# A change to a kernel

A Trainium2 kernel in raw Bass. Each change is traced through the code before it is run; then its result is given, and at the end why.

## The inputs

From the reference program:

~~~python
D_MODEL = 1024
BATCH = 1
SEQ = 256
DEPTH = 2
GRID_W = 64
CTX_LEN = 256
RET_HEADS = 4
RET_DK = 128
RET_DV = 256
RET_CHUNK = 128
RET_GAMMA_EXP0 = 5
NA_HEADS = 8
NA_DH = 64
NA_KH_MAX = 8
NA_KW = 16
FOU_GROUPS = 4
FOU_DG = 128
N_BRANCH = 3
D_FF = 2816
ROPE_BASE = 10000.0
LN_EPS = 1e-6
RET_QK_W = RET_HEADS * RET_DK
RET_V_W = RET_HEADS * RET_DV
NA_W = NA_HEADS * NA_DH
FOU_W = FOU_GROUPS * FOU_DG
SPLIT_SIZES = (RET_QK_W, RET_QK_W, RET_V_W, RET_V_W, NA_W, NA_W, NA_W, FOU_W, N_BRANCH * D_MODEL)
SPLIT_POINTS = tuple(sum(SPLIT_SIZES[:i + 1]) for i in range(len(SPLIT_SIZES) - 1))
D_IN = sum(SPLIT_SIZES)
DEEPNORM_ALPHA = (2 * DEPTH) ** 0.25
DEEPNORM_BETA = (8 * DEPTH) ** -0.25
kernel_name = 'hybrid_retention_natten_fnet_prefix_trunk'
~~~

The reference program's inputs, by name, type and shape:

~~~text
x: float32 [1, 256, 1024]
c: float32 [1, 1024]
ctx: float32 [1, 256, 1024]
c_ctx: float32 [1024]
ada_w: float32 [2, 1024, 9216]
ada_b: float32 [2, 9216]
ln_w: float32 [2, 3, 1024]
ln_b: float32 [2, 3, 1024]
ffa_w1: float32 [2, 1024, 2816]
ffa_w3: float32 [2, 1024, 2816]
ffa_w2: float32 [2, 2816, 1024]
mix_w_in: float32 [2, 1024, 8192]
ret_decay_logit: float32 [2, 2, 4]
ret_gn_w: float32 [2, 1024]
ret_gn_b: float32 [2, 1024]
ret_w_out: float32 [2, 1024, 1024]
na_rpb: float32 [2, 8, 15, 31]
na_w_out: float32 [2, 512, 1024]
fou_w_out: float32 [2, 512, 1024]
mix_w_o: float32 [2, 1024, 1024]
ffb_w1: float32 [2, 1024, 2816]
ffb_w3: float32 [2, 1024, 2816]
ffb_w2: float32 [2, 2816, 1024]
~~~

## The kernel

This version passes the check below. Parts that the changes do not touch are left out, as marked.

~~~python
import itertools
from contextlib import ExitStack
import concourse.bass as bass
from concourse import mybir
F32 = mybir.dt.float32
F32R = mybir.dt.float32r
ALU = mybir.AluOpType
ACT = mybir.ActivationFunctionType
AXX = mybir.AxisListType.X
P = 128
D = 1024
KD = D // P
# ... lines 13 to 33 left out
SUBS = 3 * DEPTH
AR = 2
# ... lines 36 to 54 left out
def plan():
    at, u = {}, 0
    def put(name, n):
        nonlocal u
        at[name] = u
# ... lines 60 to 73 left out
    at["end"] = u
    return at
def trunk(nc, io, out):
# ... lines 77 to 79 left out
    with ctx:
        def sem(name):
            return ctx.enter_context(nc.semaphore(name))
        def sb(name, shape, dt=F32, scope=ctx):
            return scope.enter_context(nc.sbuf_tensor(name, shape, dt))
        ps = ctx.enter_context(nc.psum_tensor("ps", [P, 8, 512], F32))
        adaT = sb("adaT", [P, DEPTH, 72])
        modT = sb("modT", [P, 2, 2, KD, 2])
        ident = sb("ident", [P, P])
# ... lines 89 to 97 left out
        c2 = sb("c2", [P, 2, KD])
        st = sb("st", [P, 2, 2, 12])
# ... lines 100 to 106 left out
        x = sb("x_res", [P, NT, D])
# ... lines 108 to 112 left out
        araw = sb("araw", [P, AR, D])
        acc = sb("acc", [P, 2, D])
        gateB = sb("gateB", [P, 2, D])
        gbias = sb("gbias", [P, D])
        crow = gbias[0:KD, 0:2 * P].rearrange("k (a p) -> k a p", a=2)
        class Scope(ExitStack):
            tag = ""
        with Scope() as s:
            lnw, lnb = sb("lnw", [P, D], scope=s), sb("lnb", [P, D], scope=s)
            tA, tB = sb("tA", [P, 2, D], scope=s), sb("tB", [P, 2, D], scope=s)
            adarow = tA[0:72, 1, 0:2 * P].rearrange("p (l c) -> p l c", l=DEPTH)
            pad = tA[0:NH * RPB_R, 0, 0:DEPTH * TAB].rearrange("p (l c) -> p l c", l=DEPTH)
        with Scope() as s:
            rv = sb("rv", [P, NT, RH * DV], scope=s)
            dist = sb("dist", [P, 4, 2, SEQ], scope=s)
        with Scope() as s:
            fu = sb("fu", [P, FG, TOK], scope=s)
            fA = sb("fA", [P, 2, 2, 2 * P], scope=s)
        with Scope() as s:
            nk = sb("nk", [P, 4, TOK], scope=s)
            nv = sb("nv", [P, NT, NH, P], scope=s)
        with Scope() as s:
            oh = sb("oh", [P, KD, TOK], F32R, scope=s)
            sg = sb("sg", [P, 3, TOK], scope=s)
        sb("low", [P, 6, D])
        with Scope() as ffn:
            g = sb("g", [P, KF, TOK], scope=ffn)
# ... lines 140 to 146 stand in the diff
                kq = sb("kq", [P, 8, TOK], scope=s)
                dec = sb("dec", [P, 2, 4, SEQ], scope=s)
                dec2 = sb("dec2", [P, 2, SEQ], scope=s)
                rp = sb("rp", [P, 2, 4, SEQ], scope=s)
                rq2 = sb("rq2", [P, 2, 2, SEQ], scope=s)
                sb("before_dft", [P, 768], scope=s)
                dft_d = sb("dft_d", [P, 2 * P], scope=s)
                dft_n = sb("dft_n", [P, 2, 2, SEQ], scope=s)
            with Scope() as s:
                stage_m = (sb("stage_h_m", [P, KD, SEQ], F32R, scope=s), sb("stage_l_m", [P, KD, SEQ], F32R, scope=s))
                wo_x = sb("wo_x", [P, RING, 2, UN], F32R, scope=s)
            fh = sb("fh", [P, FG, TOK], F32R, scope=mix)
            fl = sb("fl", [P, FG, TOK], F32R, scope=mix)
            with Scope() as s:
                nq = sb("nq", [P, NH, TOK], scope=s)
            ah = sb("ah", [P, FG, TOK], F32R, scope=mix)
            al = sb("al", [P, FG, TOK], F32R, scope=mix)
            with Scope() as s:
                bias = sb("bias", [P, 4, LT, SEQ], scope=s)
                prob = sb("prob", [P, 4, TOK], scope=s)
                probT = sb("probT", [P, 2, TOK], scope=s)
            with Scope() as s:
                ol = sb("ol", [P, KD, TOK], F32R, scope=s)
# ... lines 170 to 175 left out
        shift_in, scale_in = [[sem(f"{n}{k}") for k in range(KD)] for n in ("shift_in", "scale_in")]
        scale_done = sem("scale_done")
        scale_copied, shift_turned, shift_taken, shift_ctx = [sem(n) for n in ("scale_copied", "shift_turned", "shift_taken", "shift_ctx")]
        lg_abs, lg_exp, lg_ready = sem("lg_abs"), sem("lg_exp"), sem("lg_ready")
        ada_loaded = [sem(f"ada_loaded{i}") for i in range(AR)]
        ada_step, adab_turned, adab_copied, adab_ready = [sem(n) for n in ("ada_step", "adab_turned", "adab_copied", "adab_ready")]
        gbias_in, first_mm, ada_mm, mod_taken, gate_ready, mods_ready = [sem(n) for n in ("gbias_in", "first_mm", "ada_mm", "mod_taken", "gate_ready", "mods_ready")]
# ... lines 183 to 297 left out
        MERGE_ADA = KD + 2
        MERGE_PACE = ((2, 2, 2, 0, 3, 3, 2, 0), (2, 2, 2, 2, 2, 2, 2, 0))
        MERGE_LOADS = ((0, 2, 2, 2, 2, 3, 2, 1), (0, 2, 2, 2, 2, 2, 2, 2))
        ada_ops = list(itertools.accumulate((chunk_streams(s, w) for i in range(-1, SUBS) for s, w in chunks(i) for _ in range(KD)),
                                            initial=0))
        def load_bias(queue, l, h):
            for r in range(ROWS):
                row = (l * NH + h) * RPB_R + 7 - r
                src = bass.AP(tab.tensor, offset=row * TAB, ap=[[1, GRID_W], [TAB, ROWS], [1, GRID_W]])
                part = (r % 2) * GRID_W
                queue.dma_start(bias[part:part + GRID_W, h % 4, r // 2, :].rearrange("p (r c) -> p r c", r=ROWS), src)\
                     .then_inc(bias_in[h % 4], 16)
        block = ctx.enter_context(nc.Block())
        @block.sync
        def _(sp):
            def unit(u, src):
                if u >= RING:
                    sp.wait_ge(w_split, u - RING + 1)
                s = u % RING
                k = src.shape[1]
                sp.dma_start(raw[:, s, :].rearrange("p (k n) -> p k n", k=k), src).then_inc(loaded[s], 16)
# ... lines 319 to 325 stand in the diff
            def gate_bias(i):
                if i:
                    sp.wait_ge(gate_ready, gate_halves(i))
                c = (i % 3 * 3 + 2) * D
                sp.dma_start(gbias[:], io["ada_b"][i // 3, c:c + D].partition_broadcast(P)).then_inc(gbias_in, 16)
            def rows(w, c0, n, k0=0, k1=KD):
                return w[k0 * P:k1 * P, bass.ds(c0, n)].rearrange("(k p) n -> p k n", p=P)
# ... lines 333 to 340 stand in the diff
                    sp.wait_ge(g_sum, 5 + 40 * (i // 3 + 1))
                elif i >= 1:
                    sp.wait_ge(x_ready, post0(i))
                sp.dma_start(lnw[:], io["ln_w"][i // 3, i % 3].partition_broadcast(P)).then_inc(ln_in, 16)
                sp.dma_start(lnb[:], io["ln_b"][i // 3, i % 3].partition_broadcast(P)).then_inc(ln_in, 16)
            def ffn(i):
                l, w = i // 3, "ffa" if i % 3 == 0 else "ffb"
                w1, w3, w2 = io[w + "_w1"][l], io[w + "_w3"][l], io[w + "_w2"][l]
                u = AT["w13", i]
                n_ada = KD * len(chunks(i))
                issued = 0
                pace = FFN_ADA if i + 1 < SUBS else LAST_ADA
                for q, (p, lo, hi) in enumerate(ffn_steps(i)):
                    unit(u + 2 * q, rows(w1, p * P, P))
                    upto = min(n_ada, sum(pace[:max(q - 4, 0)]) + AR)
                    for n in range(issued, upto):
                        ada_load(i, n)
                    issued = upto
                    unit(u + 2 * q + 1, rows(w3, p * P, P))
                    if i == 0 and q == 2:
                        for t in range(LT):
                            sp.dma_start(x[:, LT + t, :], io["ctx"][0, t * P:(t + 1) * P, :]).then_inc(ctx_in, 16)
# ... lines 363 to 370 left out
            def mixer(l):
                i = 3 * l + 1
                win = io["mix_w_in"][l]
# ... lines 374 to 377 left out
                for k in range(KD):
                    unit(AT["rv", l] + k, rows(win, C_RV, D, k, k + 1))
# ... lines 380 to 383 left out
                for n in range(AR):
# ... lines 385 to 388 left out
                for j in range(4):
                    unit(AT["nv", l] + j, rows(win, C_NV, 512, 2 * j, 2 * j + 2))
                    if j:
                        ada_load(i, AR + j - 1)
                for n in range(AR + 3, MERGE_ADA):
                    ada_load(i, n)
                for h in range(4, NH):
                    sp.wait_ge(n_max, n0[l] + len(n_items[l]) // 4 * (h // 2 - 2) + 3 + h % 2)
                    load_bias(sp, l, h)
                u = AT["merge", l]
                for mm in range(KD):
# ... lines 400 to 402 left out
                    unit(v + 1, rows(io["ret_w_out"][l], c, P))
                    unit(v + 2, rows(win, c + (C_GT + D), P))
                    unit(v + 3, rows(io["na_fou_w_out"][l], c, P))
                    for n in range(MERGE_LOADS[l][mm]):
                        ada_load(i, MERGE_ADA + sum(MERGE_LOADS[l][:mm]) + n)
                    unit(v + 4, rows(win, c + (C_GT + 2 * D), P))
                for q in range(KD):
                    unit(AT["wo", l] + q, rows(io["mix_w_o"][l], 0, D, q, q + 1))
# ... lines 411 to 415 left out
            sp.wait_ge(x_ready, post0(SUBS - 1) + 1)
            sp.dma_start(out[0, 0:P, :], x[:, 0, :]).then_inc(stored, 16)
            for h in range(2):
                sp.wait_ge(x_ready, post0(SUBS - 1) + 2 + h)
                sp.dma_start(out[0, P:2 * P, h * 512:(h + 1) * 512], x[:, 1, h * 512:(h + 1) * 512]).then_inc(stored, 16)
            sp.wait_ge(stored, 16 * 3)
        @block.scalar
        def _(act):
# ... lines 424 to 533 left out
            def tables(q):
                if HEAD <= q < HEAD + 4:
                    dst, name = ((swap, "k_swap"), (ropeC, "k_rope_c"), (ropeS, "k_rope_s"), (wmask, "k_wmask"))[q - HEAD]
                    act.dma_start(dst[:], io[name]).then_inc(const_in, 16)
                elif HEAD + 4 <= q < HEAD + 4 + DEPTH:
                    l = q - HEAD - 4
                    act.dma_start(gnw[:, l, :], io["ret_gn_w"][l].rearrange("(k p) -> p k", p=P), allow_slow_non_contiguous=True).then_inc(const_in, 16)
                    act.dma_start(gnb[:, l, :], io["ret_gn_b"][l].rearrange("(k p) -> p k", p=P), allow_slow_non_contiguous=True).then_inc(const_in, 16)
                elif q == HEAD + 4 + DEPTH:
                    act.dma_start(lgt[:], io["ret_decay_logit"].rearrange("l d h -> (l d h)").partition_broadcast(P)).then_inc(const_in, 16)
# ... lines 544 to 606 left out
            def mixer(l):
# ... lines 608 to 620 left out
                act.dma_start(dist[:], io["k_dist"]).then_inc(dist_in, 16)
                act.dma_start(dft_d[:], io["k_dft_d"]).then_inc(dft_in, 16)
                act.dma_start(dft_n[:], io["k_dft_n"]).then_inc(dft_in, 16)
# ... lines 624 to 684 left out
            act.sem_inc(g_sig, 3)
            act.dma_start(ident[:], io["k_ident"]).then_inc(ident_in, 16)
            for t in range(LT):
                act.dma_start(x[:, t, :], io["x"][0, t * P:(t + 1) * P, :]).then_inc(x_in, 16)
            act.wait_ge(c_turned, 2)
            A.activation(c2s, ps[:, 5, 0:2 * KD].rearrange("p (a k) -> p a k", a=2), ACT.Sigmoid).then_inc(c_sig, 1)
            for l in range(DEPTH):
                act.dma_start(adarow[:, l, :], io["ada_b"][l].rearrange("(r c) -> r c", c=P)).then_inc(adab_in, 16)
            act.wait_ge(pad_zero, 1)
            for l in range(DEPTH):
                act.dma_start(pad[:, l, 48:48 + RPB_C], io["na_rpb"][l].rearrange("h r c -> (h r) c")).then_inc(pad_in, 16)
# ... lines 696 to 704 left out
        @block.gpsimd
        def _(pool):
# ... lines 707 to 712 left out
            def rstd(which, i, t, done):
                m = mv[:, which, t]
                if not eps_vec(which, i, t):
                    link(G.tensor_scalar(m[:, 1:2], m[:, 1:2], EPS, None, ALU.add))
                ins = G.tensor_tensor(m[:, 2:3], m[:, 1:2], nhalf[:, 0:1], ALU.pow)
                if which == 0 or (i, t) in VEC_TILES:
                    ins.then_inc(done, 1)
                    return
                link(ins)
                link(G.tensor_tensor(m[:, 3:4], m[:, 0:1], m[:, 2:3], ALU.mult))
                G.tensor_scalar(m[:, 3:4], m[:, 3:4], -1.0, None, ALU.mult).then_inc(done, 1)
# ... lines 724 to 737 left out
            for l in range(DEPTH):
# ... lines 739 to 751 left out
                for h in range(NH):
                    pool.wait_ge(bias_in[h % 4], 16 * ROWS * (l * NH // 4 + h // 4 + 1))
                    b = bias[:, h % 4].rearrange("p q (r c) -> p (q r) c", c=GRID_W)
                    G.tensor_tensor(b, b, wmask[:].unsqueeze(1).broadcast_to([P, LT * ROWS, GRID_W]), ALU.add)\
# ... lines 756 to 758 left out
        @block.vector
        def _(dve):
# ... lines 761 to 765 left out
                dve.wait_ge(dve_step, steps[0])
            def f(ap):
                return ap.bitcast(F32)
            def split(u):
                if u >= END:
                    return
                dve.wait_ge(w_rounded, u + 1)
                s = u % RING
                high, low = w_home(u)
                V.tensor_tensor(low, raw[:, s, :], f(high), ALU.subtract).then_inc(w_split, 1)
            def ada(i, n):
                s, w = chunks(i)[n // KD]
                kt, m = n % KD, ada0(i) + n
                dve.wait_ge(ada_loaded[m % AR], 16 * ((m - KD) // AR + 1))
                for st in range(chunk_streams(s, w)):
                    c = c2[:, st, kt:kt + 1]
                    if kt == 0:
                        if m:
                            dve.wait_ge(ada_mm, ada_sums(i) + (0, gate_halves(i + 1) - gate_halves(i), gate_halves(i + 1) - gate_halves(i) + mod_sums(i))[n // KD])
                        ins = V.tensor_scalar(acc[:, st], araw[:, m % AR], c, None, ALU.mult)
                    else:
# ... lines 787 to 802 stand in the diff
                    dve.wait_ge(ada_mm, ada_sums(i) + 2 * st + h + 1)
                    w = slice(h * 512, (h + 1) * 512)
                    V.scalar_tensor_tensor(out=gateB[:, st, w], in0=ps[:, banks[h], :], scalar=float(DV), in1=gbias[:, w], op0=ALU.mult,
                                           op1=ALU.add).then_inc(gate_ready, 1)
            def take_mods(s, w, bank, scale):
                ns = htiles(s) // LT
                c = s % 3 * 3 * KD + w * KD
                y = ps[:, bank, w * 2 * KD:(w + 1) * 2 * KD].rearrange("p (k s) -> p k s", k=KD)
                b = adaT[:, s // 3, c:c + KD].unsqueeze(2).broadcast_to([P, KD, ns])
                V.scalar_tensor_tensor(out=modT[:, s % 2, w, :, 0:ns], in0=y[:, :, 0:ns], scalar=scale, in1=b, op0=ALU.mult,
                                       op1=ALU.add).then_inc(mods_ready, 1)
            def turned_mods(i, w):
                t = i + 1
                ns = htiles(t) // LT
                c = t % 3 * 3 * KD + w * KD
                dve.wait_ge(ada_mm, ada_sums(i + 1) - 1 + w)
                for st in range(ns):
                    b0 = free_bank(i, st)
                    y = ps[:, b0:b0 + 2].rearrange("p a n -> p (a n)").rearrange("p (k n) -> p k n", k=KD)
                    ins = V.tensor_reduce(modT[:, t % 2, w, :, st], y, AXX, ALU.add)
                link(ins)
                m = modT[:, t % 2, w, :, 0:ns]
                b = adaT[:, t // 3, c:c + KD].unsqueeze(2).broadcast_to([P, KD, ns])
                V.tensor_tensor(m, m, b, ALU.add).then_inc(mods_ready, 1)
            def mixer_mods(i, w, st):
# ... lines 828 to 831 left out
                dve.wait_ge(ada_mm, ada_sums(i) + gate_halves(i + 1) - gate_halves(i) + w * ns + st + 1)
                y = ps[:, b0:b0 + 2].rearrange("p a n -> p (a n)").rearrange("p (k n) -> p k n", k=KD)
                V.tensor_reduce(modT[:, t % 2, w, :, st], y, AXX, ALU.add).then_inc(mod_taken, 1)
                if st == ns - 1:
# ... lines 836 to 838 left out
                    V.tensor_tensor(m, m, b, ALU.add).then_inc(mods_ready, 1)
            def stats(src, which, i, t, done):
# ... lines 841 to 843 left out
                moments(which, i, t, done)
            def moments(which, i, t, done):
                ins = V.bn_aggr(mv[:, which, t, 0:2], st[:, which, t % 2, 0:12])
                if eps_vec(which, i, t):
                    link(ins)
                    ins = V.tensor_scalar(mv[:, which, t, 1:2], mv[:, which, t, 1:2], EPS, None, ALU.add)
                ins.then_inc(done, 1)
            def residual_halves(i, t):
                k, a, b = i - 1, tA[:, t % 2], OUT_BANKS[i - 1][t]
                u, n = (AT["wo", k // 3], KD) if k % 3 == 1 else (AT["w2", k], KF)
                for h in range(2):
# ... lines 855 to 859 left out
                    link(V.scalar_tensor_tensor(out=a[:, w], in0=ps[:, b + h, :], scalar=1.0 if k % 3 == 1 else 0.5,
                                                in1=gateB[:, t // LT, w], op0=ALU.mult, op1=ALU.mult))
                    link(V.scalar_tensor_tensor(out=a[:, w], in0=x[:, t, w], scalar=ALPHA, in1=a[:, w], op0=ALU.mult, op1=ALU.add))
# ... lines 863 to 865 left out
            def normalise(i, t):
                dve.wait_ge(pre_rstd, pre0(i) + t + 1)
                dve.wait_ge(pre_norm, pre0(i) + t)
                V.tensor_scalar(tB[:, t % 2], x[:, t], mv[:, 1, t, 0:1], mv[:, 1, t, 2:3], ALU.subtract, ALU.mult).then_inc(pre_norm, 1)
            def modulate(i, t):
# ... lines 871 to 875 left out
                for k in range(KD):
                    ins = V.tensor_scalar(tB[:, t % 2, k * P:(k + 1) * P], y[:, k], modT[:, i % 2, 1, k, s:s + 1],
                                          modT[:, i % 2, 0, k, s:s + 1], ALU.mult, ALU.add)
                ins.then_inc(h_mod_vec, 1)
            def residual(i, t):
# ... lines 881 to 892 left out
                    dve.wait_ge(unit_done, u + n * (1 + t // LT))
                dve.wait_ge(gate_ready, gate_halves(i))
                link(V.scalar_tensor_tensor(out=a, in0=ps[:, b:b + 2].rearrange("p a n -> p (a n)"),
                                            scalar=1.0 if k % 3 == 1 else 0.5, in1=gateB[:, t // LT], op0=ALU.mult, op1=ALU.mult))
                link(V.scalar_tensor_tensor(out=a, in0=x[:, t], scalar=ALPHA, in1=a, op0=ALU.mult, op1=ALU.add))
                stats(a, 0, k, t, post_stat)
            def front(i, t):
                a = tA[:, t % 2]
                dve.wait_ge(post_stat, post0(i - 1) + t + 1)
                link(V.scalar_tensor_tensor(out=a, in0=a, scalar=mv[:, 0, t, 0:1], in1=lnw[:], op0=ALU.subtract, op1=ALU.mult))
                dve.wait_ge(post_rstd, post0(i - 1) + t + 1)
                n = 2 if i == SUBS and t == 1 else 1
                for h in range(n):
                    w = slice(h * D // n, (h + 1) * D // n)
                    V.scalar_tensor_tensor(out=x[:, t, w], in0=a[:, w], scalar=mv[:, 0, t, 2:3], in1=lnb[:, w], op0=ALU.mult,
                                           op1=ALU.add).then_inc(x_ready, 1)
                if i < SUBS and t < htiles(i):
                    dve.wait_ge(x_ready, post0(i - 1) + t + 1)
                    stats(x[:, t], 1, i, t, pre_stat)
            def rest(i, t):
                dve.wait_ge(h_hi, pre0(i) + t + 1)
# ... lines 914 to 927 stand in the diff
                for l in range(DEPTH):
# ... lines 929 to 935 stand in the diff
                modulate(0, 1)
                split(0)
                for t in range(LT):
# ... lines 939 to 948 stand in the diff
                dve.wait_ge(shift_taken, st + 1)
                V.tensor_tensor(m, m, adaT[:, 0, 0:KD], ALU.add).then_inc(shift_ctx if st else mods_ready, 1)
            def begin(i, u):
                if both(i - 1) and i % 3 != 2:
                    residual(i, 2)
                    for j in range(RING):
                        split(u + j)
                    return
                if not both(i - 1):
                    residual(i, 0)
                    residual_halves(i, 1)
                    front(i, 0)
                    front(i, 1)
                if i < SUBS and both(i - 1):
                    normalise(i, 1)
                    residual(i, 2)
                    modulate(i, 1)
                    rest(i, 0)
                    split(u)
                    rest(i, 1)
                    for j in range(1, RING):
# ... lines 970 to 1003 left out
                    if both(i):
                        k0 = q - n
                        if k0 == 4:
                            residual(i + 1, 0)
                        if k0 == 6:
                            residual(i + 1, 1)
                        if k0 == 8:
                            front(i + 1, 0)
                        if k0 == 10:
                            front(i + 1, 1)
                        if k0 == 16:
                            rest(i + 1, 0)
                        if k0 == 18:
                            rest(i + 1, 1)
            def ffn(i):
                u, m = AT["w13", i], ff0(i)
                B, steps = in_banks(i), ffn_steps(i)
                n_ada, n = KD * len(chunks(i)), 0
                pace, gate_step = (FFN_ADA, 12) if i + 1 < SUBS else (LAST_ADA, 9)
                for q, (p, lo, hi) in enumerate(steps):
                    v, j = u + 2 * q, q % 2
# ... lines 1025 to 1030 stand in the diff
                            stats(x[:, 1 + q], 1, 0, 1 + q, pre_stat)
                        if i and q == 0:
                            residual(i, 3)
                        if i and q in (1, 3):
                            front(i, 2 + q // 2)
                        if q == 4:
                            rest(i, 2)
                    if q >= len(steps) - TAIL:
                        stage(i, g, KF, q - (len(steps) - TAIL))
                    split(v + 4)
                    dve.wait_ge(ff_sig, m + q + 1)
                    V.tensor_tensor(sgb, sgb, ps[:, B[2 * j], lo:hi], ALU.mult).then_inc(ff_gate, 1)
                    if htiles(i) == NT and q == 6:
                        rest(i, 3)
                    split(v + 5)
                    dve.wait_ge(ff_gate, m + q + 1)
                    dve.wait_ge(unit_done, v + 2)
                    V.tensor_tensor(g[:, p, lo:hi], sgb, ps[:, B[2 * j + 1], lo:hi], ALU.mult).then_inc(ff_mul, 1)
                    if q == gate_step:
                        for st in range(streams(i)):
                            b0 = free_bank(i, st)
# ... lines 1052 to 1059 left out
            def decay_logs():
                dve.wait_ge(lg_exp, 1)
                link(V.tensor_scalar(small[:, 2], small[:, 1], 2.0, None, ALU.add))
                link(V.reciprocal(small[:, 3], small[:, 2]))
                link(V.tensor_tensor(small[:, 2], small[:, 1], small[:, 3], ALU.mult))
                link(V.tensor_tensor(small[:, 3], small[:, 2], small[:, 2], ALU.mult))
                link(V.tensor_scalar(small[:, 4], small[:, 3], 1.0 / 15, None, ALU.mult))
                for c in (13, 11, 9, 7, 5, 3):
                    link(V.scalar_tensor_tensor(out=small[:, 4], in0=small[:, 4], scalar=1.0 / c, in1=small[:, 3],
                                                op0=ALU.add, op1=ALU.mult))
                link(V.tensor_scalar(small[:, 4], small[:, 4], 1.0, -2.0, ALU.add, ALU.mult))
                link(V.tensor_tensor(small[:, 4], small[:, 4], small[:, 2], ALU.mult))
                V.scalar_tensor_tensor(out=small[:, 5], in0=lgt[:], scalar=0.0, in1=small[:, 4], op0=ALU.min,
                                       op1=ALU.add).then_inc(lg_ready, 1)
                dve.wait_ge(lg_ready, 1)
            def rope(l, j, k, bank):
                t = kq[:, k, 0:SEQ]
                dve.wait_ge(rope_mm, 8 * l + j + 1)
                V.tensor_tensor(rq2[:, j % 2, 0], ps[:, bank, 0:SEQ], ropeS[:], ALU.mult)
                link(V.tensor_tensor(t, t, ropeC[:], ALU.mult))
                V.tensor_tensor(t, t, rq2[:, j % 2, 0], ALU.add).then_inc(rope_done, 1)
            def dec_first(l, h):
                ff_, bb = 2 * l * RH + h, (2 * l + 1) * RH + h
                d = dec[:, h % 2, 0:2]
                link(V.tensor_scalar(d, dist[:, 0], small[:, 5, ff_:ff_ + 1], None, ALU.mult))
                V.scalar_tensor_tensor(out=d, in0=dist[:, 1], scalar=small[:, 5, bb:bb + 1], in1=d, op0=ALU.mult,
                                       op1=ALU.add).then_inc(dec_arg, 1)
# ... lines 1087 to 1090 left out
            def retention(l):
                items, b = r_items[l], r0[l]
                per = len(items) // RH
                def probs(t):
                    h, s = items[t]
                    if t % per == 0:
                        dve.wait_ge(dec_exp, RH * l + h + 1)
                        V.tensor_tensor(dec[:, h % 2, 2:4], dec[:, h % 2, 2:4], dec2[:], ALU.add).then_inc(dec_ready, 1)
# ... lines 1099 to 1104 left out
                    V.scalar_tensor_tensor(out=rp[:, t % 2, 0:n], in0=y, scalar=float(DK ** -0.5), in1=dec[:, h % 2, 0:n],
                                           op0=ALU.mult, op1=ALU.mult).then_inc(r_prob, 1)
                def variance(t):
                    dve.wait_ge(r_var, b + t + 1)
                    V.tensor_scalar(rve[:, t % 4], ps[:, 6, 0:LT], EPS, None, ALU.add).then_inc(r_vare, 1)
                def finish(t):
# ... lines 1111 to 1114 left out
                    for a in range(2):
                        k = 2 * h + a
                        ins = V.scalar_tensor_tensor(out=kq[:, 4 * a + h, w], in0=ps[:, 7, 0:SEQ], scalar=gnw[:, l, k:k + 1],
                                                     in1=kq[:, 4 * a + h, w], op0=ALU.mult, op1=ALU.mult)
                    ins.then_inc(r_taken, 1)
                    dve.wait_ge(r_taken, b + t + 1)
                    for a in range(2):
                        k = 2 * h + a
                        ins = V.scalar_tensor_tensor(out=rgz[:, k, w], in0=kq[:, 4 * a + h, w], scalar=gnb[:, l, k:k + 1],
                                                     in1=rgz[:, k, w], op0=ALU.add, op1=ALU.mult)
# ... lines 1125 to 1137 left out
            def attention(l, N):
                items, b = n_items[l], n0[l]
                per = len(items) // NH
                def invert(t):
# ... lines 1142 to 1144 left out
                    V.tensor_scalar(w, w, nmax[:, t % 3, 3:4], None, ALU.mult).then_inc(n_norm, 1)
                def maximum(t):
# ... lines 1147 to 1149 left out
                    if s == 0:
                        if q == 0:
                            dve.wait_ge(bias_masked, NH * l + h + 1)
                        link(V.tensor_tensor(y[:, 0:SEQ], y[:, 0:SEQ], bias[:, h % 4, q], ALU.add))
                    link(V.tensor_reduce(nmax[:, t % 3, 0:1], y[:, 0:key_n(items[t])], AXX, ALU.max))
                    V.tensor_scalar(nmax[:, t % 3, 1:2], nmax[:, t % 3, 0:1], -1.0, None, ALU.mult).then_inc(n_max, 1)
# ... lines 1156 to 1178 left out
            def mixer(l):
# ... lines 1180 to 1202 left out
                for p in range(4):
                    dve.wait_ge(rg_sig, 4 * l + p + 1)
                    w = rgz[:, 2 * p:2 * p + 2, 0:N]
                    V.tensor_tensor(w, w, rp[:, p % 2].rearrange("p a n -> p (a n)").rearrange("p (a n) -> p a n", a=2)[:, :, 0:N],
                                    ALU.mult).then_inc(rg_silu, 1)
# ... lines 1208 to 1211 left out
                for t in range(NT):
# ... lines 1213 to 1218 left out
                    link(V.tensor_reduce(m, y, AXX, ALU.add))
                    link(V.tensor_scalar(m, m, 1.0 / DV, None, ALU.mult))
# ... lines 1221 to 1251 left out
                for mm in range(KD):
                    v, q = u + 5 * mm, 5 + 40 * l + 5 * mm
                    z = rgz[:, mm, 0:N]
                    def gated(w, out, bank, uu):
                        dve.wait_ge(g_sig, 3 + 24 * l + 3 * mm + w + 1)
                        dve.wait_ge(unit_done, v + uu)
                        V.tensor_tensor(out, sg[:, w, 0:N], ps[:, bank, 0:N], ALU.mult).then_inc(g_sum, 1)
# ... lines 1259 to 1263 left out
                    for n, (w, bank) in enumerate(((1, 3), (2, 4))):
# ... lines 1265 to 1271 left out
                        V.tensor_tensor(z, z, sg[:, w, 0:N], ALU.add).then_inc(g_sum, 1)
# ... lines 1273 to 1280 left out
            dve.sem_inc(ff_mul, 2)
            dve.sem_inc(in_copied, 4)
            dve.sem_inc(g_sum, 5)
            dve.wait_ge(c_sig, 1)
            V.tensor_tensor(c2[:], ps[:, 5, 0:2 * KD].rearrange("p (a k) -> p a k", a=2), c2s, ALU.mult).then_inc(c_silu, 1)
# ... lines 1286 to 1294 left out
        @block.tensor
        def _(pe):
            T = nc.tensor
            def three(out, a, b, start, stop):
                T.matmul(out, a[0], b[0], start=start, stop=False)
                T.matmul(out, a[0], b[1], start=False, stop=False)
                return T.matmul(out, a[1], b[0], start=False, stop=stop)
            def ready(u):
                pe.wait_ge(w_split, u + 1)
            def form_a(u, bank, src, n, kts=KD, row=0, last=True, n0=0, src_at={}):
                s = u % RING
                if row == 0:
                    ready(u)
                for kt in range(kts):
                    if kt in src_at:
                        pe.wait_ge(*src_at[kt])
                    c = (row + kt) * P
                    ins = three(ps[:, bank, n0:n], (wh[:, s, c:c + P], wl[:, s, c:c + P]),
                                (src[0][:, kt, n0:n], src[1][:, kt, n0:n]), kt == 0, kt == kts - 1)
                if last:
                    ins.then_inc(unit_done, 1)
# ... lines 1316 to 1330 stand in the diff
                for h in range(2):
                    T.matmul(ps[:, banks[h], :], mean256[:], acc[:, st, h * 512:(h + 1) * 512], start=True, stop=True).then_inc(ada_mm, 1)
            def ada_mods(i, w, bank):
                pe.wait_ge(ada_step, ada_ops[ada0(i) + (w + (2 if i >= 0 else 1)) * KD])
                for k in range(KD):
                    for st in range(htiles(i + 1) // LT):
                        c = 2 * (w * KD + k) + st
                        ins = T.matmul(ps[:, bank, c:c + 1], acc[:, st, k * P:(k + 1) * P], mean256[:, 0:1], start=True, stop=True)
                ins.then_inc(ada_mm, 1)
            def ada_turns(i, w):
                pe.wait_ge(ada_step, ada_ops[ada0(i) + (w + 2) * KD])
                for st in range(htiles(i + 1) // LT):
                    for k in range(KD):
                        ins = T.transpose(ps[:, free_bank(i, st) + k // 4, (k % 4) * P:(k % 4 + 1) * P], acc[:, st, k * P:(k + 1) * P], ident[:])
                ins.then_inc(ada_mm, 1)
            def mixer_turn(i, w, st):
                pe.wait_ge(ada_step, ada_ops[ada0(i) + (w + 2) * KD])
                before = 4 * (i // 3) + w * (htiles(i + 1) // LT) + st
                if before:
                    pe.wait_ge(mod_taken, before)
                b0 = mod_bank(w, st)
                for k in range(KD):
                    ins = T.transpose(ps[:, b0 + k // 4, (k % 4) * P:(k % 4 + 1) * P], acc[:, st, k * P:(k + 1) * P], ident[:])
                ins.then_inc(ada_mm, 1)
            def turn(i, t):
                b = h_bank(i, t)
                pe.wait_ge(pre_norm, pre0(i) + t + 1)
                for k in range(KD):
                    ins = T.transpose(ps[:, b + k // 4, (k % 4) * P:(k % 4 + 1) * P], tB[:, t % 2, k * P:(k + 1) * P], ident[:])
# ... lines 1360 to 1430 left out
                                    ins.then_inc(y_half, 1)
                        continue
                    for q in range(total - TAIL, total):
                        if t == t0:
                            staged(q)
                        ins = product(q, t, last=q == total - 1)
                        if t > t0:
                            ins.then_inc(unit_done, 1)
                        elif q == total - 1:
                            ins.then_inc(y_tile, 1)
            def ffn(i):
                u, m = AT["w13", i], ff0(i)
                B, src = in_banks(i), (hh, hl)
                gate_step = 12 if i + 1 < SUBS else 9
                if i % 3 == 2 and not both(i - 1):
                    turn(i, 0)
                    turn(i, 1)
                pe.wait_ge(h_lo, pre0(i) + LT)
                for q, (p, lo, hi) in enumerate(ffn_steps(i)):
                    v, j = u + 2 * q, q % 2
                    if hi == TOK and lo == 0:
# ... lines 1452 to 1457 stand in the diff
                        for st in range(streams(i)):
                            b0 = free_bank(i, st)
                            ada_gates(i, st, (b0, b0 + 1))
                    if i + 1 < SUBS and q == 17:
                        pe.wait_ge(gate_ready, gate_halves(i + 1))
                        ada_turns(i, 0)
                    if i + 1 < SUBS and q == 22:
                        pe.wait_ge(mods_ready, 2 * i + 3)
                        ada_turns(i, 1)
                    form_a(v + 1, B[2 * j + 1], src, hi, n0=lo)
                pe.wait_ge(gate_ready, gate_halves(i + 1))
                if i + 1 < SUBS:
                    pe.wait_ge(mods_ready, 2 * (i + 2))
                down(i, AT["w2", i], KF)
            def token_form(u, n, width_, tile_done, order, banks_free, between={}):
                kt_per = UN // width_
                def product(k, t):
                    s = (u + k) % RING
                    for kk in range(kt_per):
                        kt = k * kt_per + kk
                        a = (hh[:, kt, t * P:(t + 1) * P], hl[:, kt, t * P:(t + 1) * P])
# ... lines 1479 to 1503 left out
            def retention(l):
                items, b = r_items[l], r0[l]
                def scores(t):
# ... lines 1507 to 1509 left out
                    for j, kt in enumerate(range(NT) if s == 0 else range(LT, NT)):
                        ins = T.matmul(ps[:, 2 * (t % 2) + j // 2, (j % 2) * SEQ:(j % 2 + 1) * SEQ],
# ... lines 1512 to 1514 left out
                def values(t):
# ... lines 1516 to 1520 left out
                    for a in range(2):
                        for j, kt in enumerate(kts):
                            c = h * DV + a * P
                            ins = T.matmul(ps[:, 4 + t % 2, a * SEQ:(a + 1) * SEQ], rv[:, kt, c:c + P], rp[:, t % 2, j],
                                           start=j == 0, stop=j == len(kts) - 1)
                    ins.then_inc(r_out, 1)
                def variance(t):
# ... lines 1528 to 1530 left out
                    for q in range(LT):
                        for a in range(2):
                            ins = T.matmul(ps[:, 6, q:q + 1], rq2[:, t % 2, a, q * P:(q + 1) * P], mean256[:, 0:1],
                                           start=a == 0, stop=a == 1)
                    ins.then_inc(r_var, 1)
                def spread(t):
# ... lines 1537 to 1539 left out
                    for q in range(LT):
                        ins = T.matmul(ps[:, 7, q * P:(q + 1) * P], rve[:, t % 4, q:q + 1].broadcast_to([P, P]), ident[:],
# ... lines 1542 to 1565 left out
            def attention(l):
                items, b = n_items[l], n0[l]
                per = len(items) // NH
                def scores(t):
# ... lines 1570 to 1573 left out
                    T.matmul(ps[:, SCORE_BANKS[t % 3], 0:key_n(items[t])], nq[:, q_slot(h), c:c + P],
                             nk[:, h // 2, s * SEQ:TOK], start=True, stop=True).then_inc(n_score, 1)
                def turned(t):
# ... lines 1577 to 1579 left out
                    for j in range(key_n(items[t]) // P):
                        w = slice(j * P, (j + 1) * P)
                        ins = T.transpose(ps[:, 2 + t % 2, w], prob[:, t % 4, w], ident[:])
                    ins.then_inc(n_turn, 1)
                def values(t):
# ... lines 1585 to 1591 left out
                    for j, kt in enumerate(kts):
                        ins = T.matmul(ps[:, 4 + pr % 2, c:c + P], nv[:, kt, h], probT[:, t % 2, j * P:(j + 1) * P],
# ... lines 1594 to 1606 left out
            def mixer(l):
# ... lines 1608 to 1616 left out
                for m, slot in enumerate(slots):
# ... lines 1618 to 1623 left out
                    if slot[0] == "rope":
                        _, j, k = slot
                        pe.wait_ge(in_copied, c0 + 3 + KD + j + 1)
                        T.matmul(ps[:, B[m % 4], 0:SEQ], swap[:], kq[:, k, 0:SEQ], start=True, stop=True).then_inc(rope_mm, 1)
# ... lines 1628 to 1642 left out
                token_form(AT["rv", l], KD, D, rv_tile, (1, 2, 0, 3), rv_banks)
# ... lines 1644 to 1648 left out
                for t in range(len(f_items[l]) + 1):
                    if t < len(f_items[l]):
# ... lines 1651 to 1656 left out
                        for a in range(2):
                            c = s * SEQ + a * P
                            ins = T.matmul(ps[:, 4 + t % 2, a * SEQ:(a + 1) * SEQ], fu[:, gr, c:c + P], dft_d[:], start=True, stop=True)
# ... lines 1660 to 1663 left out
                    if t >= 1:
# ... lines 1665 to 1668 left out
                        for a in range(2):
                            for part in range(2):
                                ins = T.matmul(ps[:, 6 + v % 2, 0:SEQ], fA[:, v % 2, a, part * P:(part + 1) * P],
# ... lines 1672 to 1702 left out
                    if mm == 3 and htiles(i + 1) == NT:
                        mixer_turn(i, 0, 1)
                project(l)
            pe.wait_ge(ident_in, 16)
            pe.wait_ge(c_in, 32)
            for a in range(2):
                T.transpose(ps[:, 5, a * KD:(a + 1) * KD], crow[:, a], ident[0:KD, 0:KD]).then_inc(c_turned, 1)
            pe.wait_ge(c_silu, 1)
            for u in range(KD):
                first(u)
                if u == RING - 1:
                    pe.wait_ge(adab_in, 16 * DEPTH)
                    for l in range(DEPTH):
                        T.transpose(ps[:, 6, l * 72:(l + 1) * 72], adarow[:, l, :], ident[0:72, 0:72]).then_inc(adab_turned, 1)
                if u in (5, 6):
                    turn(0, u - 5)
            pe.wait_ge(adab_copied, 1)
            shift_turn(0)
            pe.wait_ge(scale_copied, 1)
            for k in range(KD):
# ... lines 1723 to 1730 stand in the diff
                mixer(l)
                ffn(3 * l + 2)
def constants():
    import numpy as np
    f32 = np.float32
    k = {"k_ident": np.eye(P, dtype=f32)}
    swap = np.zeros((P, P), f32)
    C, S = np.zeros((P, SEQ), f32), np.zeros((P, SEQ), f32)
    pos = np.arange(SEQ)
    q = DK // 4
    freq = (f32(10000.0) ** (-np.arange(q, dtype=f32) / f32(q))).astype(f32)
    for half, p in enumerate((pos // GRID_W, pos % GRID_W)):
        ang = p.astype(f32)[None, :] * freq[:, None]
        for a in range(2):
            rows = slice(half * 2 * q + a * q, half * 2 * q + (a + 1) * q)
            C[rows], S[rows] = np.cos(ang), np.sin(ang)
        for j in range(q):
            m = half * 2 * q + j
            swap[m + q, m] = -1
            swap[m, m + q] = 1
# ... lines 1751 to 1769 left out
_INS = ['x', 'c', 'ctx', 'c_ctx', 'ada_w', 'ada_b', 'ln_w', 'ln_b', 'ffa_w1', 'ffa_w3', 'ffa_w2', 'mix_w_in',
        'ret_decay_logit', 'ret_gn_w', 'ret_gn_b', 'ret_w_out', 'na_rpb', 'mix_w_o',
        'ffb_w1', 'ffb_w3', 'ffb_w2']
def kernel(**inputs):
# ... lines 1774 to 1777 left out
    arrays, io = {}, {}
    both = [("na_fou_w_out", np.concatenate([inputs["na_w_out"], inputs["fou_w_out"]], axis=1))]
    for name, a in [(n, inputs[n]) for n in _INS] + both + list(constants().items()):
        a = np.ascontiguousarray(a)
        arrays[f"in_{name}"] = a
        io[name] = nc.dram_tensor(f"in_{name}", a.shape, mybir.dt.from_np(a.dtype), kind="ExternalInput").ap()
    out = nc.dram_tensor("out_0", (1, SEQ, D), F32, kind="ExternalOutput").ap()
    trunk(nc, io, out)
    r = run_bass_kernel_spmd(nc, [arrays], core_ids=[0])
    return r.results[0]["out_0"]
~~~

## The check

Each version is built for the chip and then run in the instruction-level simulator with its race detector on. The run must end, and the outputs must be finite and agree with the reference within bounds. A version can fail by a data race, a semaphore race, a deadlock, NaN or inf, wrong values, a read of memory that it has not written, or a refusal by the build. The simulator fills memory that was never written with NaN and refuses most reads of bytes that still belong to an earlier tile.

## Change 1, to the kernel above

~~~diff
--- before.py
+++ after.py
@@ -140,7 +140,8 @@
             sgf = sb("sgf", [P, 2, TOK], scope=ffn)
             stage_f = (sb("stage_h_f", [P, TAIL, SEQ], F32R, scope=ffn), sb("stage_l_f", [P, TAIL, SEQ], F32R, scope=ffn))
         with Scope() as s:
-            first_w = sb("first_w", [P, 2, KD, D], scope=s)
+            first_w = sb("first_w", [P, 2 * KD, D], scope=s)
+            SHIFT_AT, SCALE_AT = (7, 8, 9, 10, 12, 13, 14, 15), (0, 1, 2, 3, 4, 5, 6, 11)
         with Scope() as mix:
             rgz = sb("rgz", [P, KD, TOK], scope=mix)
             with Scope() as s:
@@ -319,7 +320,7 @@
             def ada_load(i, n):
                 s, w = chunks(i)[n // KD]
                 kt, m = n % KD, ada0(i) + n
-                if m >= AR:
+                if m >= KD + AR:
                     sp.wait_ge(ada_step, ada_ops[m - AR + 1])
                 sp.dma_start(araw[:, m % AR, :], io["ada_w"][s // 3, kt * P:(kt + 1) * P, bass.ds((s % 3 * 3 + w) * D, D)])\
                   .then_inc(ada_loaded[m % AR], 16)
@@ -333,8 +334,8 @@
             sp.dma_start(crow[:, 0], io["c"].rearrange("a (k p) -> (a k) p", p=P)).then_inc(c_in, 16)
             sp.dma_start(crow[:, 1], io["c_ctx"].rearrange("(k p) -> k p", p=P)).then_inc(c_in, 16)
             for k in range(KD):
-                for w, done in ((0, shift_in[k]), (1, scale_in[k])):
-                    sp.dma_start(first_w[:, w, k, :], io["ada_w"][0, k * P:(k + 1) * P, w * D:(w + 1) * D]).then_inc(done, 16)
+                for w, at, done in ((0, SHIFT_AT[k], shift_in[k]), (1, SCALE_AT[k], scale_in[k])):
+                    sp.dma_start(first_w[:, at, :], io["ada_w"][0, k * P:(k + 1) * P, w * D:(w + 1) * D]).then_inc(done, 16)
             def ln_params(i):
                 if i % 3 == 1:
                     sp.wait_ge(unit_done, AT["wo", i // 3])
@@ -787,16 +788,15 @@
                         dve.wait_ge(ada_step, ada_ops[m - 1] + st + 1)
                         ins = V.scalar_tensor_tensor(out=acc[:, st], in0=araw[:, m % AR], scalar=c, in1=acc[:, st], op0=ALU.mult, op1=ALU.add)
                     ins.then_inc(ada_step, 1)
-            def first_term(n):
+            def first_term(st, n):
                 dve.wait_ge(shift_in[n], 16)
-                for st in range(2):
-                    c = c2[:, st, n:n + 1]
-                    if n == 0:
-                        ins = V.tensor_scalar(acc[:, st], first_w[:, 0, n], c, None, ALU.mult)
-                    else:
-                        dve.wait_ge(ada_step, ada_ops[n - 1] + st + 1)
-                        ins = V.scalar_tensor_tensor(out=acc[:, st], in0=first_w[:, 0, n], scalar=c, in1=acc[:, st], op0=ALU.mult, op1=ALU.add)
-                    ins.then_inc(ada_step, 1)
+                block, c = first_w[:, SHIFT_AT[n]], c2[:, st, n:n + 1]
+                if n == 0:
+                    ins = V.tensor_scalar(acc[:, st], block, c, None, ALU.mult)
+                else:
+                    dve.wait_ge(ada_step, KD * st + n)
+                    ins = V.scalar_tensor_tensor(out=acc[:, st], in0=block, scalar=c, in1=acc[:, st], op0=ALU.mult, op1=ALU.add)
+                ins.then_inc(ada_step, 1)
             def take_gates(i, st, banks):
                 dve.wait_ge(gbias_in, 16 * (i + 1))
                 for h in range(2):
@@ -914,14 +914,14 @@
                 V.tensor_tensor(hl[:, :, t * P:(t + 1) * P], tB[:, t % 2].rearrange("p (k n) -> p k n", k=KD),
                                 f(hh[:, :, t * P:(t + 1) * P]), ALU.subtract).then_inc(h_lo, 1)
             def first_norm():
-                first_term(0)
+                first_term(0, 0)
                 for t in range(LT):
                     dve.wait_ge(x_in, 16 * LT)
                     stats(x[:, t], 1, 0, t, pre_stat)
-                    first_term(1 + t)
+                    first_term(0, 1 + t)
                 normalise(0, 1)
                 for n in range(1 + LT, KD - 1):
-                    first_term(n)
+                    first_term(0, n)
                 dve.wait_ge(adab_turned, DEPTH)
                 V.tensor_copy(adaT[:].rearrange("p l r -> p (l r)"), ps[:, 6, 0:DEPTH * 72]).then_inc(adab_copied, 1)
                 dve.wait_ge(adab_copied, 1)
@@ -929,7 +929,7 @@
                     b = adaT[:, l].rearrange("p (s w k) -> p s w k", w=3, k=KD)[:, :, 1, :]
                     ins = V.tensor_scalar(b, b, 1.0, None, ALU.add)
                 link(ins)
-                first_term(KD - 1)
+                first_term(0, KD - 1)
                 first_shift(0)
                 dve.wait_ge(first_mm, 1)
                 take_mods(0, 1, 0, 1.0)
@@ -939,10 +939,11 @@
                     rest(0, t)
                 for j in range(1, RING):
                     split(j)
-                first_shift(1)
+                for n in range(3):
+                    first_term(1, n)
             def first_shift(st):
                 dve.wait_ge(shift_turned, st + 1)
-                y = ps[:, 6:8].rearrange("p a n -> p (a n)").rearrange("p (k n) -> p k n", k=KD)
+                y = ps[:, 6 - 6 * st:8 - 6 * st].rearrange("p a n -> p (a n)").rearrange("p (k n) -> p k n", k=KD)
                 m = modT[:, 0, 0, :, st]
                 ins = V.tensor_reduce(m, y, AXX, ALU.add)
                 ins.then_inc(shift_taken, 1)
@@ -1025,6 +1026,11 @@
                     sgb = sgf[:, j, lo:hi]
                     if i == 0 and q == HEAD + 8 + DEPTH:
                         decay_logs()
+                    if i == 0 and q < 3:
+                        for k in range(3 + 2 * q, min(5 + 2 * q, KD)):
+                            first_term(1, k)
+                    if i == 0 and q == 3:
+                        first_shift(1)
                     if htiles(i) == NT:
                         if i == 0 and q in (1, 2):
                             dve.wait_ge(ctx_in, 16 * LT)
@@ -1316,15 +1322,13 @@
             def first(u):
                 pe.wait_ge(scale_in[u], 16)
                 for h in range(2):
-                    ins = T.matmul(ps[0:2, h, :], c2[:, :, u], first_w[:, 1, u, h * 512:(h + 1) * 512], start=u == 0, stop=u == KD - 1)
+                    ins = T.matmul(ps[0:2, h, :], c2[:, :, u], first_w[:, SCALE_AT[u], h * 512:(h + 1) * 512], start=u == 0, stop=u == KD - 1)
                 if u == KD - 1:
                     ins.then_inc(scale_done, 1)
             def shift_turn(st):
-                pe.wait_ge(ada_step, ada_ops[KD - 1] + st + 1)
-                if st:
-                    pe.wait_ge(shift_taken, st)
+                pe.wait_ge(ada_step, KD * (st + 1))
                 for k in range(KD):
-                    ins = T.transpose(ps[:, 6 + k // 4, (k % 4) * P:(k % 4 + 1) * P], acc[:, st, k * P:(k + 1) * P], ident[:])
+                    ins = T.transpose(ps[:, 6 - 6 * st + k // 4, (k % 4) * P:(k % 4 + 1) * P], acc[:, st, k * P:(k + 1) * P], ident[:])
                 ins.then_inc(shift_turned, 1)
             def ada_gates(i, st, banks):
                 pe.wait_ge(ada_step, ada_ops[ada0(i) + KD])
@@ -1452,6 +1456,11 @@
                         pe.wait_ge(h_lo, pre0(i + 1))
                     pe.wait_ge(ff_mul, m + q + 1)
                     form_a(v, B[2 * j], src, hi, n0=lo)
+                    if i == 0 and q == 2:
+                        shift_turn(1)
+                        pe.sem_inc(ada_mm, 1)
+                    if i == 0 and q == 5:
+                        pe.wait_ge(shift_taken, 2)
                     if htiles(i) == NT and q in (3, 5):
                         turn(i, 2 + q // 4)
                     if q == gate_step:
@@ -1723,8 +1732,6 @@
                 c = 2 * (KD + k)
                 ins = T.transpose(ps[:, 0, c:c + 2], gateB[0:2, 0, k * P:(k + 1) * P], ident[0:2, 0:2])
             ins.then_inc(first_mm, 1)
-            shift_turn(1)
-            pe.sem_inc(ada_mm, 1)
             pe.wait_ge(mods_ready, 2)
             for l in range(DEPTH):
                 ffn(3 * l)
~~~

### Trace

1. The diff, hunk by hunk.
   - `first_w` goes from `[P, 2, KD, D]` to `[P, 2 * KD, D]`, with the slot maps `SHIFT_AT` and `SCALE_AT`.
   - `ada_load` waits on `ada_step` only from `m >= KD + AR`.
   - The first DMAs go to the mapped slots.
   - `first_term(st, n)` handles one stream and waits for `KD * st + n`.
   - `first_norm` issues stream 0 in the old places, and at its end terms 0 to 2 of stream 1 in place of `first_shift(1)`.
   - `first_shift(st)` reads banks 6-7 for stream 0 and banks 0-1 for stream 1.
   - The vector FFN runs stream 1 terms at q 0 to 2 and `first_shift(1)` at q 3.
   - `first(u)` reads `SCALE_AT[u]`. `shift_turn` waits for 8 or 16, writes 6-7 or 0-1, and drops its `shift_taken` wait.
   - The tensor FFN gets `shift_turn(1)` and `pe.sem_inc(ada_mm, 1)` at q 2, and a `shift_taken` wait at q 5. The prologue copies of the first two go.

2. Slot maps. `SHIFT_AT` is {7,8,9,10,12,13,14,15} and `SCALE_AT` is {0..6,11}. Together they name each of 0..15 once. The size stays 16 × 4096 = 65,536 B per partition. Every reader uses the map of its writer: `shift_in[n]` goes with `SHIFT_AT[n]` and `scale_in[u]` with `SCALE_AT[u]`. No index leaves the tensor.

3. Does the FFN overwrite shift blocks that are now read later? `first_w` shares its start with `g`, since scope `ffn` has closed. `g` holds 22 × 512 × 4 = 45,056 B, which is slots 0 to 10, two panels a slot. `sgf` takes 4096 B, bytes 45,056 to 49,151, exactly slot 11. The stages start at slot 12.
   - Shift slots 7 to 10 lie under panels 14 to 21, and 12 and 13 under the stages.
   - The last late read is term 7 (slot 15) at q 2. Stage writes come only for `q >= len(steps) - TAIL`.
   - `g[:, p, lo:hi]` is written by the vector queue itself, after `ff_sig`, `ff_gate` and `unit_done` waits. The body of `ffn_steps` is left out. With panels in rising order, q 0 to 2 write only slots 0 and 1, both scale.

4. `sgf` on slot 11 is written by ScalarE for step 0. The old reader there was scale term 3; now it is term 7, read by `first(7)`. That matmul precedes every FFN matmul on TensorE. The Trainium skill's TensorE page says MATMULs complete in program order, and the vector engine's work on bank 0 before the FFN waits for `first_mm`, which comes after `first(7)`. Step 0's activation needs FFN products issued later still. The slot is free in time. Slots 0 and 1 under panels 0 to 2 close by the same order through `unit_done`.

5. `ada_step` counts. Stream 0: term 0 has no wait, term 1 waits for 1, term 7 waits for 7, and the final value is 8. Stream 1: term 0 writes the fresh `acc[:, 1]` and makes 9; term 1 waits for 8+1, term 3 for 11, term 7 for 15, final 16. `shift_turn(0)` waits for 8, `shift_turn(1)` for 16. All increments come from one FIFO engine, so the ninth cannot stand in for the eighth. `ada_ops[8]` is still 16, so later counts hold.

6. All terms present? The prologue issues 0,1,2. At q 0 `range(3, 5)`, at q 1 `range(5, 7)`, at q 2 `range(7, 8)`. That is 0..7, once each.

7. `ada_load`. `ada` waits for `16 * ((m - KD) // AR + 1)`, so araw use starts at m = 8. Loads m = 8 and 9 fill fresh slots 0 and 1. m = 10 waits for `ada_ops[9]`, which is the reader of m = 8. The removed waits guarded no earlier reader of `araw`. Had they stayed, m = 9 would have held SP for 16 during FFN step 0. SP's writes of the x context tiles near there go to fresh memory.

8. Is there a cycle at q 2 and 3? TensorE at q 2 waits for `ff_mul` m + 3; with the initial 2 this needs the vector multiply of step 0. Then `shift_turn(1)` needs 16, which the vector queue reaches at the top of q 2, before that step's `ff_sig`. The vector q 3 then waits for `shift_turned` 2, given after TensorE's first product of q 2. That product's unit 4 (relative) is split by vector step 0. TensorE at q 5 waits for `shift_taken` 2, given at vector q 3, whose input is already issued. The context tiles' shift is ready at q 3, and `rest(0, 2)` is called at q 4, later in the vector queue. No cycle appears in the printed lines.

9. Banks 0 and 1. Earlier users are `first` and the turned scale in bank 0. `take_mods` reads bank 0, and TensorE still waits for `mods_ready` 2 before the FFN. The copy of bank 0-1 into `gateB` precedes `first_mm`. So `shift_turn(1)` overwrites only consumed data. Dropping the `shift_taken` wait closes because streams use different banks.

10. Could FFN products or `turn(0, 2)` at q 3 touch banks 0-1 while the vector engine reduces them? Bodies of `in_banks` and `h_bank` are left out. The added wait stands directly before `turn(0, 3)` at q 5, which fits banks 0-1 belonging to that tile and the q 3 tile to another pair. At q 12 both free pairs are used by the gates, behind the same wait. Nothing printed assigns 0-1 to an earlier use.

11. `pe.sem_inc(ada_mm, 1)` after the transposes: the Trainium skill's PSUM page says a sequencer increment is no completion signal. Can `ada(0, 0)` overwrite `acc` too soon? The vector queue waits for `shift_turned` 2, attached to the last transpose, at q 3. Any `ada` from q 3 on follows that wait. An `ada` at q 0 or 1 would wait for `ada_mm` before stream 1's term 7 is issued and could hang. The values of `FFN_ADA` and the call are left out. SP's `pace[:max(q - 4, 0)]` does not decide the first nonzero entry. The first gate sum is due only at q 12, so eight terms fit after q 3.

12. `modT[:, 0, 0, :, 1]` is written later than before, while stream 0's entries are other elements. `shift_ctx` remains its signal, attached to the final add, so a reader behind that semaphore sees finished values. Operands are fp32 in SBUF, or one PSUM input for the reduction, and legal.

13. Weighing: overlays, counts and waits close on the printed lines. The riskiest new access is the late read of `first_w` during the FFN, closed by slots 7-10 and 12-15 lying beyond the early `g` panels and `sgf`. The remaining risks are the omitted pace (a hang) and bank functions (a race). The forecast is a pass.

Verdict before the run: it passes the check (chance of passing: 75 in 100).

### Result

The version passed the check. It also gave the right result on a Trainium2 chip.

## Why change 1 passed

A near version deadlocked:

~~~text
DeadlockException: Deadlock detected!
simulate(): machine quiescent with 59 timeline(s) still parked — deadlock:
  core 0 I-10067: parked on SemWait { wait: SyncWait { sync_type: semaphore, id: 105, ant_name: Some("w_split"), wait_mode: sem_ge_imm, wait_value: Some(2), wait_reg: None }, receive_overhead_ns: 29 }
  core 0 I-10084:
~~~

From that version to this one:

~~~diff
--- before.py
+++ after.py
@@ -321,5 +321,5 @@
                 s, w = chunks(i)[n // KD]
                 kt, m = n % KD, ada0(i) + n
-                if m >= AR:
+                if m >= KD + AR:
                     sp.wait_ge(ada_step, ada_ops[m - AR + 1])
                 sp.dma_start(araw[:, m % AR, :], io["ada_w"][s // 3, kt * P:(kt + 1) * P, bass.ds((s % 3 * 3 + w) * D, D)])\
~~~

The version holds because `if m >= KD + AR:` lets SP issue the first two `araw` loads without waiting for `ada_step`. In FFN 0 at q 0, SP issues `unit(u + 2 * q, ...)`, then `AR` = 2 calls of `ada_load`, and only then the second unit. These loads are m = 8 and m = 9 (`ada0(0)` is taken as `KD`, its body being left out). They fill fresh `araw` slots.

With `if m >= AR:`, m = 8 waits for `ada_ops[7]` = 14. Both streams once ran in the prologue, so 14 came early. Now stream 0 gives only 8, and `first_norm` runs `split(j)` from j = 1 before the first `first_term(1, n)`. `split(1)` waits for `w_rounded` 2, hence for unit 1, which SP has not issued. SP waits for DVE and DVE for unit 1.

The near version's message fits: a timeline is parked on `w_split` with wait value 2, the value that `ready(1)` on TensorE would want, so likely TensorE waiting for unit 1. The message prints no other pair. The two versions differ only in this condition. From m = 10 the wait remains: `ada_ops[9]` covers the reader of m = 8, so slot reuse is still ordered. The rule comes from the code.

The trace in hindsight. The forecast was right, but step 7 reached only half of the deciding point: that the removed waits guarded no earlier reader of `araw`. It missed that keeping them deadlocks.

Step 7 is false in "m = 9 would have held SP for 16 during FFN step 0": m = 8 stops SP first, at 14, before the second unit of q 0, so m = 9 is not reached. Step 8 looked for cycles at q 2 and 3 but did not follow SP's order at q 0.

Steps 3, 9, 10 and 11 leaned on left-out bodies or values (`ffn_steps`, the copy into `gateB`, `in_banks`, `h_bank`, `FFN_ADA`). The pass settles them for the simulator; the chip result shows right values there.

To carry over. When work that raises a counting semaphore is moved later, check each wait on that count whose queue must first issue loads that the moved work stands behind, and test whether the wait still guards any reader.
